# A change to a kernel

A Trainium2 kernel in Tile. Each change is traced through the code before it is run; then its result is given, and at the end why.

## The inputs

From the reference program:

~~~python
D_MODEL = 1024
BATCH = 1
SEQ = 1024
DEPTH = 1
MEM_LEN = 256
HEAD_DIM = 64
NSA_HEADS = 8
NSA_GROUPS = 2
NSA_HPG = NSA_HEADS // NSA_GROUPS
NSA_WIDTH = NSA_HEADS * HEAD_DIM
KV_WIDTH = NSA_GROUPS * HEAD_DIM
CMP_BLOCK = 32
CMP_STRIDE = 16
CMP_HIDDEN = 256
SLC_BLOCK = 64
SLC_TOPK = 16
WINDOW = 512
NSA_Q_BLOCK = 64
FORCE = 1e6
CONV_WIDTH = 512
CONV_KSIZE = 31
MEM_HEADS = 4
MEM_HEAD_DIM = 128
MEM_WIDTH = MEM_HEADS * MEM_HEAD_DIM
N_BRANCH = 3
D_FF = -(-8 * D_MODEL // (3 * 256)) * 256
IN_COLS = NSA_WIDTH + 6 * KV_WIDTH + 3 * NSA_HEADS + 2 * CONV_WIDTH + MEM_WIDTH + N_BRANCH * D_MODEL
RMS_EPS = 1e-6
LN_EPS = 1e-5
kernel_name = "nsa_conformer_memxattn_gated_hybrid"
_drawn_inputs = setup_inputs
def setup_inputs(seed: int = 0) -> dict:
    key = jax.random.key(seed)
    k = jax.random.split(key, 24)
    f32 = jnp.float32
    L = DEPTH
    def nrm(kk, shape, fan_in):
        return jax.random.normal(kk, shape, f32) * (fan_in ** -0.5)
    def gain(kk, shape):
        return 1.0 + 0.02 * jax.random.normal(kk, shape, f32)
    def small(kk, shape):
        return 0.01 * jax.random.normal(kk, shape, f32)
    return {
        "x": jax.random.normal(k[0], (BATCH, SEQ, D_MODEL), f32),
        "mem": jax.random.normal(k[1], (BATCH, MEM_LEN, D_MODEL), f32),
        "norm_mix": gain(k[2], (L, D_MODEL)),
        "w_in": nrm(k[3], (L, D_MODEL, IN_COLS), D_MODEL),
        "nsa_qk_norm": gain(k[4], (L, 4, HEAD_DIM)),
        "cmp_pos": 2.0 * small(k[5], (L, 2, CMP_BLOCK, HEAD_DIM)),
        "cmp_w1": nrm(k[6], (L, 2, CMP_BLOCK * HEAD_DIM, CMP_HIDDEN), CMP_BLOCK * HEAD_DIM),
        "cmp_w2": nrm(k[7], (L, 2, CMP_HIDDEN, HEAD_DIM), CMP_HIDDEN),
        "w_nsa_out": nrm(k[8], (L, NSA_WIDTH, D_MODEL), NSA_WIDTH),
        "conv_w": nrm(k[9], (L, CONV_KSIZE, 1, CONV_WIDTH), CONV_KSIZE),
        "conv_b": small(k[10], (L, CONV_WIDTH)),
        "conv_ln_g": gain(k[11], (L, CONV_WIDTH)),
        "conv_ln_b": small(k[12], (L, CONV_WIDTH)),
        "w_conv_out": nrm(k[13], (L, CONV_WIDTH, D_MODEL), CONV_WIDTH),
        "norm_mem": gain(k[14], (L, D_MODEL)),
        "w_mem_kv": nrm(k[15], (L, D_MODEL, 2 * MEM_WIDTH), D_MODEL),
        "mem_qk_norm": gain(k[16], (L, 2, MEM_HEAD_DIM)),
        "w_mem_out": nrm(k[17], (L, MEM_WIDTH, D_MODEL), MEM_WIDTH),
        "w_out": nrm(k[18], (L, D_MODEL, D_MODEL), D_MODEL),
        "norm_ffn": gain(k[19], (L, D_MODEL)),
        "w_gate": nrm(k[20], (L, D_MODEL, D_FF), D_MODEL),
        "w_up": nrm(k[21], (L, D_MODEL, D_FF), D_MODEL),
        "w_down": nrm(k[22], (L, D_FF, D_MODEL), D_FF),
    }
def setup_inputs(seed=0):
    import zlib
    import numpy as np
    out = dict(_drawn_inputs(seed))
    spreads = {}
    factors = {'norm_mix': 6.408,
     'nsa_qk_norm': 8.0,
     'cmp_pos': 31.723,
     'conv_b': 39.999,
     'conv_ln_g': 32.906,
     'conv_ln_b': 182.206,
     'norm_mem': 8.0,
     'mem_qk_norm': 8.0,
     'norm_ffn': 14.336}
    for name, (base, spread) in spreads.items():
        noise = np.random.default_rng([zlib.crc32(name.encode()), seed]).standard_normal(out[name].shape)
        drawn = base * np.exp(spread * noise) if base else spread * noise
        out[name] = __import__('jax').numpy.asarray(drawn.astype(out[name].dtype))
    for name, factor in factors.items():
        out[name] = (out[name] * factor).astype(out[name].dtype)
    return out
~~~

## The kernel

This version passes the check below. Parts that the changes do not touch are left out, as marked.

~~~python
from contextlib import ExitStack
import concourse.bass as bass
import concourse.tile as tile
from concourse import mybir
from concourse.masks import make_identity
from concourse._compat import with_exitstack
F32 = mybir.dt.float32
F32R = mybir.dt.float32r
BF16 = mybir.dt.bfloat16
AF = mybir.ActivationFunctionType
OP = mybir.AluOpType
AX = mybir.AxisListType
PSUM = bass.MemoryType.PSUM
DRAM = bass.MemoryType.DRAM
P = 128
S = 1024
D = 1024
NT = S // P
KT = D // P
FF = 2816
MEM = 256
NEG = -1.0e30
BIG = 3.0e38
RMS_EPS = 1e-6
LN_EPS = 1e-5
C_Q, C_KC, C_VC, C_KV, C_G, C_A, C_AG, C_QM, C_GM = 0, 512, 640, 768, 1280, 1304, 1816, 2328, 2840
TAPS = 31
FILL, TAP = 2000000, 1000000
ORDER = mybir.DependencyInfo(mybir.DependencyClass.NoSync, mybir.DependencyReason.DATA)
N_EARLY = 12
WB, LAG, SPREAD = 6, 4, 97
TAP_LEAD = 12
N_MAIN, N_W, N_F = 16, 3, 2
@with_exitstack
def hybrid_layer_kernel(
    ctx: ExitStack, tc, x, mem, norm_mix, w_in, nsa_qk_norm, cmp_pos, cmp_w1, cmp_w2, w_nsa_out,
    conv_w, conv_b, conv_ln_g, conv_ln_b, w_conv_out, norm_mem, w_mem_kv, mem_qk_norm, w_mem_out,
    w_out, norm_ffn, w_gate, w_up, w_down, out,
):
    nc = tc.nc
    x, mem, out = x[0], mem[0], out[0]
    w_in, w_mem_kv, w_out = w_in[0], w_mem_kv[0], w_out[0]
    w_gate, w_up, w_down = w_gate[0], w_up[0], w_down[0]
    cp = ctx.enter_context(tc.tile_pool(name="consts", bufs=1))
    slabs = ctx.enter_context(tc.tile_pool(name="slabs", bufs=N_MAIN))
    wsp = ctx.enter_context(tc.tile_pool(name="wsp", bufs=N_W))
    wfp = ctx.enter_context(tc.tile_pool(name="wfp", bufs=N_F))
    stage = ctx.enter_context(tc.tile_pool(name="stage", bufs=2))
    t4p = ctx.enter_context(tc.tile_pool(name="t4p", bufs=4))
    t2p = ctx.enter_context(tc.tile_pool(name="t2p", bufs=6))
    fstp = ctx.enter_context(tc.tile_pool(name="fstp", bufs=1))
    fzp = ctx.enter_context(tc.tile_pool(name="fzp", bufs=2))
    smp = ctx.enter_context(tc.tile_pool(name="smp", bufs=12))
    cnt = [3, 3, 1]
    psp = [ctx.enter_context(tc.tile_pool(name=f"psp{i}", bufs=c, space=PSUM)) for i, c in enumerate(cnt)]
    pfp = ctx.enter_context(tc.tile_pool(name="pfp", bufs=8 - sum(cnt), space=PSUM))
    drp = ctx.enter_context(tc.tile_pool(name="drp", bufs=1, space=DRAM))
    count = [0]
    def nm(s):
        count[0] += 1
        return f"{s}_{count[0]}"
    def slab(shape, dt=F32R):
        return slabs.tile([P] + shape, dt, tag="slab", name=nm("slab"))
    def wslab(shape, dt=F32R):
        return wsp.tile([P] + shape, dt, tag="wsl", name=nm("wsl"))
    def fslab(shape, dt=F32R):
        return wfp.tile([P] + shape, dt, tag="fsl", name=nm("fsl"))
    turn = [0, 0, 0]
    def anyslab(shape, dt=F32R):
        turn[0] += 1
        return (fslab if turn[0] % 5 in (2, 4) else wslab)(shape, dt)
    def t4(shape, dt=F32):
        return t4p.tile([P] + shape, dt, tag="t4", name=nm("t4"))
    def t2(shape, dt=F32, p=P):
        return t2p.tile([p] + shape, dt, tag="t2", name=nm("t2"))
    def small(n):
        if n > 8:
            return smp.tile([P, n], F32, tag="smw", name=nm("smw"), bufs=3)
        return smp.tile([P, n], F32, tag="sm", name=nm("sm"))
    order = [i for j in range(max(cnt)) for i, c in enumerate(cnt) if j < c]
    def bank(shape, dt=F32, p=P, at=None):
        if at is None:
            turn[1] += 1
            at = order[turn[1] % len(order)]
        return psp[at].tile([p] + shape, dt, tag=f"ps{at}", name=nm("ps"))
    def fbank(shape, dt=F32, p=P):
        return pfp.tile([p] + shape, dt, tag="pf", name=nm("pf"))
    def anybank(shape, dt=F32, p=P):
        turn[2] += 1
        j = turn[2] % 8
        return fbank(shape, dt, p) if j == 7 else bank(shape, dt, p, order[j])
    def const(shape, dt, name, p=P):
        return cp.tile([p] + shape, dt, tag=name, name=name)
    class low:
        def __init__(self, by):
            self.by = by
        def __enter__(self):
            self.was = tc.cur_priority
            tc.cur_priority = self.was + self.by
        def __exit__(self, *a):
            tc.cur_priority = self.was
    def sub(eng, o, a, b):
        eng.tensor_tensor(o, a, b, op=OP.subtract)
    def split(hi, lo, src, eng=None):
        m = nc.scalar.copy(hi, src)
        return m, (eng or nc.vector).tensor_tensor(lo, src, hi.bitcast(F32), op=OP.subtract)
    roots = []
    def recip_rms(ss, n, eps, w):
        r = small(w)
        roots.append(nc.scalar.activation(r, ss, AF.Sqrt, scale=1.0 / n, bias=eps).ins)
        q = small(w)
        nc.vector.reciprocal(q, r)
        return q
    products = []
    def mm(o, a, b, start, stop):
        m = nc.tensor.matmul(o, a, b, start=start, stop=stop)
        n = 1
        for d in o.shape[1:]:
            n *= d
        products.append((m.ins, n if a.dtype == F32R else 4 * n))
        return m
    def mm3(o, ah, al, bh, bl, start, stop):
        first = mm(o, ah, bh, start, False)
        mm(o, ah, bl, False, False)
        mm(o, al, bh, False, stop)
        return first
    warm = small(1)
    nc.vector.memset(warm, 1.0)
    nc.scalar.activation(warm, warm, AF.Sqrt)
# ... lines 130 to 140 left out
    nc.gpsimd.affine_select(strip[:, 640:], strip[:, 640:], pattern=[[-1, P]], base=0, channel_multiplier=1,
                            compare_op=OP.is_ge, fill=NEG)
    cmask = const([NT, 64], BF16, "cmask")
    nc.gpsimd.memset(cmask, 0.0)
    nc.gpsimd.affine_select(cmask, cmask, pattern=[[P, NT], [-16, 64]], base=-31, channel_multiplier=1,
                            compare_op=OP.is_ge, fill=NEG)
    rowok = const([1], F32, "rowok")
    nc.gpsimd.memset(rowok, 1.0)
    nc.gpsimd.affine_select(rowok, rowok, pattern=[[0, 1]], base=-31, channel_multiplier=1,
                            compare_op=OP.is_ge, fill=0.0)
# ... lines 151 to 159 left out
    vcmp = const([2, P], F32R, "vcmp")
    zd = drp.tile([3, KT, P, S], F32, tag="zd", name="zd")
    ud = drp.tile([4, P, S], F32, tag="ud", name="ud")
    od = drp.tile([4, P, S], F32, tag="od", name="od")
    md = drp.tile([4, P, S], F32, tag="md", name="md")
    qraw = drp.tile([2, NT, P, 512], F32, tag="qraw", name="qraw")
    gcol = const([2 * KT], F32, "gcol")
    def follow(m, i, why):
        tc.add_manual_dep(m.ins, i.name, ORDER, reason=why)
    his = []
    def norm_row(v, after=None):
        ss = small(1)
        m = nc.scalar.activation(t2([D], BF16), v, AF.Square, accum_out=ss)
        if after is not None:
            follow(m, after, "squares between casts")
        r = recip_rms(ss, D, RMS_EPS, 1)
        nc.vector.tensor_scalar(v, v, r, None, op0=OP.mult)
    def turn_pair(src, g0, dests, after=None):
        for kp in range(4):
            b = turned_pair([src[:, tt, :] for tt in range(2)], kp, after)
            hi, lo = dests(kp)
            for kk in range(2):
                g = gcol[:, g0 + 2 * kp + kk:g0 + 2 * kp + kk + 1]
                his.append(nc.scalar.activation(hi[:, kk], b[:, kk], AF.Copy, scale=g).ins)
                nc.vector.scalar_tensor_tensor(lo[:, kk], b[:, kk], g, hi[:, kk].bitcast(F32), op0=OP.mult,
                                               op1=OP.subtract)
    def turned_pair(js, kp, after=None):
        b = bank([2, 256])
        for kk in range(2):
            k = 2 * kp + kk
            for tt in range(2):
                m = nc.tensor.transpose(b[:, kk, tt * P:(tt + 1) * P], js[tt][:, k * P:(k + 1) * P], ident)
                if after is not None:
                    follow(m, after, "tiles by turns with products")
        return b
    XN = [[None] * 4 for _ in range(2)]
    def xn(hl, k, half, a=0, b=512):
        return XN[half][k // 2][:, hl, k % 2, a:b]
    def rows2(src, r0):
        xs = slab([2, D], F32)
        for tt in range(2):
            nc.sync.dma_start(xs[:, tt, :], src[r0 + tt * P:r0 + (tt + 1) * P, :])
        return xs
    def rows_x(tp):
        for tt in range(2):
            norm_row(xin[tp][:, tt, :], his[-1] if tp else None)
    def turn_x(tp):
        half, q = tp // 2, tp % 2
        if q == 0:
            for kp in range(4):
                XN[half][kp] = slab([2, 2, 512])
        turn_pair(xin[tp], 0, lambda kp: tuple(XN[half][kp][:, hl, :, q * 256:(q + 1) * 256] for hl in range(2)),
                  products[-1][0] if tp else None)
    def unit(src, shape, alloc=wslab, eng=None, load=False):
        if alloc is fslab:
            st = fstp.tile([P] + shape, F32, tag="fst", name=nm("fst"))
        else:
            st = stage.tile([P] + shape, F32, tag="st", name=nm("st"))
        ld = nc.sync.dma_start(st, src)
        w = alloc([2] + shape)
        split(w[:, 0], w[:, 1], st, eng)
        return (w, ld.ins) if load else w
    def col_unit(w, c0, n=P, alloc=wslab, eng=None, load=False):
        return unit(w[:, c0:c0 + n].rearrange("(k p) c -> p k c", p=P), [w.shape[0] // P, n], alloc, eng,
                    load)
    def row_units(w, c0, alloc=wslab, eng=None):
        return [unit(w[u * 512:(u + 1) * 512, c0:c0 + 256].rearrange("(k p) c -> p k c", p=P), [4, 256], alloc, eng)
                for u in range(2)]
    def chan_proj(w, half, act=xn, n=P, alloc=bank):
        o = alloc([512])
        for k in range(KT):
            mm3(o[:n], w[:, 0, k, :], w[:, 1, k, :], act(0, k, half), act(1, k, half), k == 0, k == KT - 1)
        return o
    def tok_proj(ws, tp, act=xn, alloc=bank, between=None):
        o = alloc([2, 256])
        for tt in range(2):
            if tt == 1 and between is not None:
                between()
            t = 2 * tp + tt
            half, a = t // 4, (t % 4) * P
            for k in range(KT):
                w = ws[k // 4]
                mm3(o[:, tt, :], act(0, k, half, a, a + P), act(1, k, half, a, a + P), w[:, 0, k % 4, :],
                    w[:, 1, k % 4, :], k == 0, k == KT - 1)
        return o
    def wide_unit(w, c0, u, alloc=wslab):
        st = stage.tile([P, 2, 512], F32, tag="st", name=nm("st"))
        nc.sync.dma_start(st, wide_rows(w, c0, u))
        if alloc is t4:
            w_ = (t4([2, 512], F32R), t4([2, 512], F32R))
        else:
            w_ = alloc([2, 2, 512])
            w_ = (w_[:, 0], w_[:, 1])
        split(w_[0], w_[1], st)
        return w_
    def wide_rows(w, c0, u):
        return w[u * 256:(u + 1) * 256, c0:c0 + 512].rearrange("(k p) c -> p k c", p=P)
# ... lines 257 to 270 left out
    def queries(ws, t, j, stat):
        h = stat.shape[2]
        ps = wide_proj(ws, t)
        raw, sq = t2([512]), t2([h, 512 // h])
        m = nc.scalar.copy(raw, ps)
        if j == 0:
            follow(m, roots[-1], "behind the next rows' roots")
        nc.sync.dma_start(qraw[j, t], raw)
        nc.scalar.activation(sq, ps.rearrange("p (h d) -> p h d", h=h), AF.Square)
        nc.vector.tensor_reduce(stat[:, t, :], sq, axis=AX.X, op=OP.add)
    def stat_rms(stat):
        nc.scalar.activation(stat, stat, AF.Sqrt, scale=stat.shape[2] / 512.0, bias=RMS_EPS)
        nc.vector.reciprocal(stat, stat)
    def heads_norm(v, qn):
        a, h, d = v.shape[1:]
        sq = t2([a, h, d])
        nc.scalar.activation(sq, v, AF.Square)
        ss = small(a * h)
        nc.vector.tensor_reduce(ss, sq.rearrange("p a h d -> p (a h) d"), axis=AX.X, op=OP.add)
        r = recip_rms(ss, d, RMS_EPS, a * h)
        rb = r.rearrange("p (a h) -> p a h", a=a)[:, :, :, None].to_broadcast([P, a, h, d])
        nc.vector.tensor_tensor(qn, v, rb, op=OP.mult)
    def gain_mul(t, g):
        a, h, d = t.shape[1:]
        nc.vector.tensor_tensor(t, t, g[:, None, None, :].to_broadcast([P, a, h, d]), op=OP.mult)
# ... lines 296 to 344 left out
    def tap(ct, s):
        u, acc = U[ct][:, 0], U[ct][:, 1]
        if s == 0:
            return nc.vector.tensor_scalar(acc, u, cw[:, ct, 30:31], cw[:, ct, 31:32], op0=OP.mult, op1=OP.add)
        return nc.vector.scalar_tensor_tensor(acc[:, s:], u[:, :S - s], cw[:, ct, 30 - s:31 - s], acc[:, s:],
                                              op0=OP.mult, op1=OP.add)
# ... lines 351 to 363 left out
    st = stage.tile([P, KT, 24], F32, tag="st", name=nm("st"))
# ... lines 365 to 382 left out
    def compress_in(kind, c0):
# ... lines 384 to 393 left out
        AB = slab([2, 8, 2, 64], F32)
        A, B = AB[:, 0], AB[:, 1]
# ... lines 396 to 401 left out
    def compress(kind, A, B):
# ... lines 403 to 413 left out
        return hT
    def compress_out(kind, hT, after=None):
        o = bank([64])
        for j in range(2):
# ... lines 418 to 433 left out
        nc.scalar.copy(vcmp[64:], vcmp[:64].bitcast(F32))
    def turn_keys(cat, after):
        b = bank([P], F32R)
        follow(nc.tensor.transpose(b, cat.rearrange("p a d -> p (a d)"), identr), after, "turned behind products")
        nc.vector.tensor_copy(klast[:, :, 0:64], b.rearrange("p (g c) -> p g c", g=2).bitcast(F32))
# ... lines 439 to 446 left out
    MN = [slab([2, 4, 256]) for _ in range(2)]
    turn_pair(xs, KT, lambda kp: tuple(MN[kp // 2][:, hl, 2 * (kp % 2):2 * (kp % 2) + 2, :] for hl in range(2)))
    def mn(hl, k, half, a, b):
        return MN[k // 4][:, hl, k % 4, a:b]
    KM = slab([2, 4, 256])
    VM = slab([2, 2, 512])
    for hp in range(2):
# ... lines 454 to 465 left out
    for hp in range(2):
# ... lines 467 to 469 left out
    def mem_qT(hp, tp):
# ... lines 471 to 480 left out
        QM = t4([2, 2, 256], F32R)
        split(QM[:, 0], QM[:, 1], b)
        return QM
    def mem_softmax(hp, tp, QM):
        pm = t4([2, 2, 256])
        mx, nb, den, rec = small(4), small(4), small(4), small(4)
# ... lines 487 to 495 left out
        for tt in range(2):
            for h in range(2):
                j = 2 * tt + h
                nc.scalar.activation(pm[:, tt, h, :], bs[tt][:, h, :], AF.Exp, scale=msc, bias=nb[:, j:j + 1],
                                     accum_out=den[:, j:j + 1])
        nc.vector.reciprocal(rec, den)
        for tt in range(2):
            for h in range(2):
                j = 2 * tt + h
                nc.gpsimd.tensor_scalar(pm[:, tt, h, :], pm[:, tt, h, :], rec[:, j:j + 1], 1.0,
                                        op0=OP.mult, op1=OP.mult)
        return pm
    def mem_out(hp, tp, pm, after=None):
        pts = []
        for mb in range(2):
            b = bank([2, 256])
            for h in range(2):
                for tt in range(2):
                    m = nc.tensor.transpose(b[:, h, tt * P:(tt + 1) * P], pm[:, tt, h, mb * P:(mb + 1) * P], ident)
                    if after is not None:
                        follow(m, after, "last tiles behind the next products")
            ph, pl = t2([2, 256], F32R), t2([2, 256], F32R)
            split(ph, pl, b)
            pts.append((ph, pl))
        o = bank([2, 256])
        for h in range(2):
            hh = 2 * hp + h
# ... lines 523 to 529 left out
    def mem_attention(hp, ws):
        QM, pm = {0: mem_qT(hp, 0)}, {}
        for tp in range(5):
            if tp < 3:
                QM[tp + 1] = mem_qT(hp, tp + 1)
            if tp < 4:
                pm[tp] = mem_softmax(hp, tp, QM[tp])
                queries(ws, 4 * hp + tp, 1, rqn)
            if 0 < tp < 4 or tp == 4 and hp == 0:
                mem_out(hp, tp - 1, pm[tp - 1])
        return pm[3]
    ws = [wide_unit(w_in, C_Q, u, alloc=slab if u == 3 else wslab) for u in range(4)]
    mem_attention(0, ws)
    pm3 = mem_attention(1, ws)
    stat_rms(rqn)
    KSW = [slab([2, S]) for _ in range(2)]
    nc.vector.tensor_copy(KSW[0][:, :, 0:64], klast[:, :, 0:64].bitcast(F32))
    def key_cols(s, t):
        if s == 1:
            return KSW[1][:, :, t * P:(t + 1) * P]
        return klast if t == NT - 1 else KSW[0][:, :, 64 + t * P:64 + (t + 1) * P]
    VSW = [slab([NT, 2, P]) for _ in range(2)]
    ws = [wide_unit(w_in, C_KV, u, alloc=t4 if u == 3 else wslab) for u in range(4)]
    def keys(t, cat):
        b = bank([2, 2, P], F32R)
        for j in range(4):
            nc.tensor.transpose(b[:, j // 2, j % 2, :], cat[:, j].rearrange("p a d -> p (a d)"), identr)
        for s in range(2):
            nc.vector.tensor_copy(key_cols(s, t), b[:, s].bitcast(F32))
    last = None
    for t in range(NT):
        v = wide_proj(ws, t).rearrange("p (s a g d) -> p s a g d", s=2, a=2, g=2)
        if t == 0:
            mem_out(1, 3, pm3, products[-1][0])
        kn = t2([2, 2, 64])
        heads_norm(v[:, :, 0], kn)
        nc.vector.tensor_tensor(kn, kn, gn[:, 2:4, None, :].to_broadcast([P, 2, 2, 64]), op=OP.mult)
        cat = t2([4, 2, 64], F32R)
        split(cat[:, :, 0, :], cat[:, :, 1, :], kn.rearrange("p s g d -> p (s g) d"))
        for s in range(2):
            split(VSW[s][:, t, :, 0:64], VSW[s][:, t, :, 64:128], v[:, s, 1])
        if last is not None:
            keys(t - 1, last)
        last = cat
    keys(NT - 1, last)
    with low(TAP):
        along = products[first_tap:]
        total, run, j = sum(n for _, n in along), 0, 0
        for m, n in along:
            while j < len(taps) and run * (len(taps) + TAP_LEAD) >= j * total:
                tc.add_manual_dep(tap(*taps[j]).ins, m.name, ORDER, reason="taps along the projections")
                j += 1
            run += n
    for ct in range(4):
        nc.sync.dma_start(ud[ct], U[ct][:, 1])
    def balanced(n):
        return [n] if n <= 4 else [n - n // 2, n // 2]
    def softmax_tail(i, g, br, h0, den, tiles):
        n = len(tiles)
        rec = small(n)
        nc.vector.reciprocal(rec, den)
        if br == 0 and i == 0:
            nc.vector.tensor_scalar(rec, rec, rowok, None, op0=OP.mult)
        for h in range(n):
            c0 = (4 * g + h0 + h) * 3 + br
            nc.gpsimd.tensor_scalar(tiles[h], tiles[h], rec[:, h:h + 1], gsb[:, i, c0:c0 + 1], op0=OP.mult, op1=OP.mult)
    QS, OB, QN, PC, anchors = {}, {}, {}, {}, []
    def load_q(i):
        QN[i] = t2([8, 64])
        nc.sync.dma_start(QN[i].rearrange("p h d -> p (h d)"), qraw[1, i])
        nc.vector.tensor_tensor(QN[i], QN[i], rqn[:, i, :, None].to_broadcast([P, 8, 64]), op=OP.mult)
    def chunks(i, br):
        if br == 2:
            k0, out = max(0, i - 4), []
            for n in balanced(i + 1 - k0):
                out.append((KSW[1], k0 * P, 0, n))
                k0 += n
            return out
        front = i + 1 if i < 3 else (2 if i < 5 else 3)
        out, at = [(KSW[0], 0, 64, front)], front
        while at < min(i + 1, NT - 1):
            n = min(i + 1, NT - 1) - at
            out.append((KSW[0], 64 + at * P, 0, n))
            at += n
        if i == NT - 1:
            out.append((klast, 0, 0, 1))
        return out
    def scores(i, g, br, hp):
        if br == 1 and hp == 0:
            if g == 0 and i + 1 < NT:
                load_q(i + 1)
            qd = t2([4, 2, 64])
            nc.gpsimd.tensor_tensor(qd, QN[i][:, 4 * g:4 * g + 4, None, :].to_broadcast([P, 4, 2, 64]),
                                    gn[:, 0, None, None, :].to_broadcast([P, 4, 2, 64]), op=OP.mult)
            b = bank([4, P], at=1)
            for h in range(4):
                nc.tensor.transpose(b[:, h, :], qd[:, h].rearrange("p a d -> p (a d)"), ident)
            QT = stage.tile([P, 2, 4, P], F32R, tag="st", name=nm("qt"))
            split(QT[:, 0], QT[:, 1], b)
            QS[(i, g)] = QT
            pc = t2([4, 64])
            PC[(i, g)] = [pc[:, h, :] for h in range(4)]
        QT, short = QS[(i, g)], PC[(i, g)]
        nb = i + 1 - (0 if br == 1 else max(0, i - 4))
        turn[0] += 1
        pt = (wslab if turn[0] % 5 < 3 else slab)([2, S], F32)
        tiles = [pt[:, h, :nb * P] for h in range(2)]
        mn_, den = small(8), small(4)
        parts = chunks(i, br)
        for h in range(2):
            hh = 2 * hp + h
            o, last = 0, None
            for ci, (K, c0, lead, n) in enumerate(parts):
                w = lead + n * P
                b = bank([512], at=0)[:, :w]
                mm(b, QT[:, 0, hh, :], K[:, g, c0:c0 + w], True, False)
                mm(b, QT[:, 1, hh, :], K[:, g, c0:c0 + w], False, True)
                if lead:
                    a_ = mn_[:, 6 + h:7 + h]
                    nc.vector.tensor_tensor_reduce(short[hh], b[:, :lead], cmask[:, i, :], op0=OP.add, op1=OP.min,
                                                   scale=-0.125, scalar=BIG, accum_out=a_)
                    nc.scalar.activation(short[hh], short[hh], AF.Exp, scale=-1.0, bias=a_,
                                         accum_out=den[:, 2 + h:3 + h])
                if ci == len(parts) - 1:
                    m = strip[:, 768 - n * P:]
                elif br == 2:
                    m = strip[:, :n * P]
                else:
                    m = strip[:, P:(n + 1) * P]
                acc = mn_[:, 3 * h + ci:3 * h + ci + 1]
                nc.vector.tensor_tensor_reduce(tiles[h][:, o:o + n * P], b[:, lead:], m, op0=OP.add, op1=OP.min,
                                               scale=-0.125, scalar=BIG if last is None else last, accum_out=acc)
                last = acc
                o += n * P
            nc.scalar.activation(tiles[h], tiles[h], AF.Exp, scale=-1.0, bias=last, accum_out=den[:, h:h + 1])
        if br == 1:
            softmax_tail(i, g, 0, 2 * hp, den[:, 2:4], short[2 * hp:2 * hp + 2])
        softmax_tail(i, g, br, 2 * hp, den[:, 0:2], tiles)
        return tiles
    def values(u, tiles):
        i, g, br, hp = u
        if br == 0:
            OB[0] = bank([4, P], at=2)
        o = OB[0]
        if br == 0:
            b = bank([4, P], at=1)
            for h in range(4):
                nc.tensor.transpose(b[:64, h, :], tiles[h], ident)
            pt = t2([4, P], F32R)
            split(pt[:64], pt[64:], b[:64])
            m = mm(o.rearrange("p h q -> p (h q)"), vcmp[:, g, :], pt.rearrange("p h q -> p (h q)"), True, False)
            anchors.append((3, m.ins))
            return
        V = VSW[br - 1]
        k0 = 0 if br == 1 else max(0, i - 4)
        nb = i + 1 - k0
        oh = o[:, 2 * hp:2 * hp + 2, :].rearrange("p h q -> p (h q)")
        for j0 in range(0, nb, 2):
            js = range(j0, min(j0 + 2, nb))
            b = bank([2, 2, P], at=1)
            pt = t4([2, 2, 2 * P], F32R)
            for j in js:
                for h in range(2):
                    nc.tensor.transpose(b[:, j - j0, h, :], tiles[h][:, j * P:(j + 1) * P], ident)
            n = len(js)
            bv = b.rearrange("p j h q -> p j (h q)")
            split(pt[:, 0, :n], pt[:, 1, :n], bv[:, :n])
            for j in js:
                for hl in range(2):
                    m = mm(oh, V[:, k0 + j, g, :], pt[:, hl, j - j0, :], False,
                           br == 2 and hp == 1 and j == nb - 1 and hl == 1)
        anchors.append((WB + nb, m.ins))
        if br == 2 and hp == 1:
            bot = t2([2, 2, P], p=64)
            nc.scalar.copy(bot, o[64:128].rearrange("p (a b) q -> p a b q", b=2))
            oT = t2([2, P])
            for par in range(2):
                nc.vector.tensor_tensor(oT[par * 64:(par + 1) * 64],
                                        o[0:64].rearrange("p (a b) q -> p a b q", b=2)[:, :, par, :],
                                        bot[:, :, par, :], op=OP.add)
            nc.sync.dma_start(od[2 * g:2 * g + 2, :, i * P:(i + 1) * P].rearrange("h p t -> p h t"), oT)
    load_q(0)
    ahead = []
    for i in range(NT):
        for g in range(2):
            for br, hp in ((1, 0), (1, 1), (2, 0), (2, 1)):
                if len(ahead) >= LAG:
                    for u_ in ahead.pop(0):
                        values(*u_)
                now = [((i, g, br, hp), scores(i, g, br, hp))]
                if (br, hp) == (1, 0):
                    now.insert(0, ((i, g, 0, 0), PC[(i, g)]))
                ahead.append(now)
    for us_ in ahead:
        for u_ in us_:
            values(*u_)
    late = (3 * KT - N_EARLY) * 2 * KT
    total = sum(w_ for w_, _ in anchors)
    spread, run = [], 0
    for w_, ins in anchors:
        run += w_
        while len(spread) < min(late, late * run * 100 // (total * SPREAD)):
            spread.append(ins)
    with low(FILL):
        for n_ in range(3 * KT):
            b_, d_ = n_ // KT, n_ % KT
            w = col_unit(w_in, C_GM + b_ * D + d_ * P, alloc=fslab,
                         eng=nc.vector if n_ < N_EARLY else nc.gpsimd)
            for h_ in range(2):
                ps = fbank([512])
                for k in range(KT):
                    first = mm3(ps, w[:, 0, k, :], w[:, 1, k, :], xn(0, k, h_), xn(1, k, h_), k == 0, k == KT - 1)
                    j = ((n_ - N_EARLY) * 2 + h_) * KT + k
                    if j >= 0:
                        tc.add_manual_dep(first.ins, spread[j].name, ORDER, reason="spread over the attention")
                z = fzp.tile([P, 512], F32, tag="fz", name=nm("fz"))
                nc.scalar.copy(z, ps)
                nc.sync.dma_start(zd[b_, d_, :, h_ * 512:(h_ + 1) * 512], z)
    def layer_norm(units):
        U = [slab([2, S], F32) for _ in range(4)]
        for ct in range(4):
            nc.sync.dma_start(U[ct][:, 1], ud[ct])
        def sum4(part):
            for a, b_ in ((0, 1), (2, 3), (0, 2)):
                i0 = U[a][:, part] if (a, b_) != (0, 2) else U[0][:, 0]
                i1 = U[b_][:, part] if (a, b_) != (0, 2) else U[2][:, 0]
                nc.vector.tensor_tensor(U[a][:, 0], i0, i1, op=OP.add)
                yield
        halves = [slice(half * 512, (half + 1) * 512) for half in range(2)]
        yield from sum4(1)
        for c in halves:
            pm_ = anybank([512])
            mm(pm_, ones, U[0][:, 0, c], True, True)
            for ct in range(4):
                nc.vector.tensor_tensor(U[ct][:, 1, c], U[ct][:, 1, c], pm_, op=OP.subtract)
# ... lines 765 to 769 left out
        for c in halves:
            pv = anybank([512])
            mm(pv, ones, U[0][:, 0, c], True, True)
            rs = t2([512])
            nc.scalar.activation(rs, pv, AF.Sqrt, scale=1.0, bias=LN_EPS)
            nc.vector.reciprocal(rs, rs)
            yield
            for ct in range(4):
                nc.vector.tensor_tensor(U[ct][:, 1, c], U[ct][:, 1, c], rs, op=OP.mult)
                if ct % 2:
                    yield
        for ct in range(4):
            nc.scalar.activation(U[ct][:, 0], U[ct][:, 1], AF.Silu, scale=cw[:, ct, 32:33], bias=cw[:, ct, 33:34])
            w = slab([2, S])
            split(w[:, 0], w[:, 1], U[ct][:, 0])
            units.append(w)
            yield
    acc = [slab([2, S], F32) for _ in range(4)]
    MG = [[None] * 4 for _ in range(2)]
    branches = ((2, w_mem_out), (0, w_nsa_out), (1, w_conv_out))
    nxt, conv = [unit(md[k], [S], alloc=slab) for k in range(4)], []
    steps = layer_norm(conv)
    for n_, (br, wt) in enumerate(branches):
        ins = nxt
        for dp in range(4):
            w = unit(wt[0, :, dp * 256:(dp + 1) * 256].rearrange("(k p) c -> p k c", p=P), [4, 256], alloc=anyslab)
            if dp == 2 and n_ == 0:
                nxt = [unit(od[k], [S], alloc=slab) for k in range(4)]
            elif n_ == 1:
                nxt = conv
            for d_ in (2 * dp, 2 * dp + 1):
                for _ in range(n_ + 1):
                    next(steps, None)
                wc = (d_ % 2) * P
                zz = t4([S])
                nc.sync.dma_start(zz, zd[br, d_])
                nc.scalar.activation(zz, zz, AF.Sigmoid)
                for half in range(2):
# ... lines 808 to 820 left out
                    if n_ == 2:
# ... lines 822 to 824 left out
                        split(m[:, 0, d_ % 2, :], m[:, 1, d_ % 2, :], a)
    def mg(hl, k, half, a, b):
        return MG[half][k // 2][:, hl, k % 2, a:b]
    hd = drp.tile([4, P, 2, D], F32, tag="hd", name="hd")
    FH = FF // P // 2
    ad = drp.tile([FF // P, P, S], F32, tag="ad", name="ad")
    ads = drp.tile([4, FH, P, 512], F32, tag="ads", name="ads")
    def emit_act(f, half, a):
        nc.sync.dma_start(ad[f][:, half * 512:(half + 1) * 512], a)
    def left_low(f, a0, a1):
        s_ = t2([512])
        sub(nc.gpsimd, s_, a0, a1)
        nc.sync.dma_start(ads[2, f], s_)
    def left_high(f, a0, a1):
        k = f - FH
        s_ = slab([4, 512], F32)
        nc.sync.dma_start(s_[:, 0], ad[k][:, 512:])
        nc.sync.dma_start(s_[:, 1], ad[k][:, :512])
        nc.gpsimd.tensor_tensor(s_[:, 0], a1, s_[:, 0], op=OP.add)
        sub(nc.gpsimd, s_[:, 1], s_[:, 0], s_[:, 1])
        sub(nc.gpsimd, s_[:, 2], a0, s_[:, 1])
        nc.sync.dma_start(ads[0, k], s_[:, 0])
        nc.sync.dma_start(ads[1, k], s_[:, 1])
        nc.sync.dma_start(ads[3, k], s_[:, 2])
    def gate_up(f):
        return [col_unit(w, f * P, alloc=anyslab) for w in (w_gate, w_up)]
    def plain(f, half, w):
        pg = chan_proj(w[0], half, alloc=anybank)
        s_ = t2([512])
        nc.scalar.activation(s_, pg, AF.Silu)
        pu = chan_proj(w[1], half, alloc=anybank)
        nc.vector.tensor_tensor(s_, pu, s_, op=OP.mult)
        emit_act(f, half, s_)
        return s_
    T = [[None] * 2 for _ in range(4)]
    raw, held, last = [None, None], [[], []], []
    def sb_fz():
        return fzp.tile([P, 2, 256], F32, tag="fz", name=nm("fz"))
    js = [[None] * 2 for _ in range(4)]
    def scale_h(t):
        ss = small(1)
        nc.vector.tensor_tensor(ss, sq2[t][:, 0:1], sq2[t][:, 1:2], op=OP.add)
        r = recip_rms(ss, D, RMS_EPS, 1)
        js[t // 2][t % 2] = t4([D])
        nc.vector.scalar_tensor_tensor(js[t // 2][t % 2], H[t // 2][:, t % 2, :], r, gff, op0=OP.mult, op1=OP.mult)
    def norm_h(tp):
# ... lines 871 to 875 left out
        at = []
        def turned(kp):
            b = turned_pair(js[tp], kp)
            at.append(split(XN[half][kp][:, 0, :, c], XN[half][kp][:, 1, :, c], b))
            return b
        def keep(n, j, v, c=c):
            if T[n][j] is None:
                T[n][j] = slab([2, 2, 512])
            two = split(T[n][j][:, 0, :, c], T[n][j][:, 1, :, c], v)
            if last:
                for pair_ in last:
                    for m, behind in zip(two, pair_):
                        tc.add_manual_dep(m.ins, behind.ins.name, ORDER, reason="sums' parts behind the rows'")
# ... lines 889 to 915 left out
    H = [None] * 4
    gff = fstp.tile([P, D], F32, tag="fst", name="gff")
    nc.sync.dma_start(gff, norm_ffn.to_broadcast([P, D]))
    sq2 = [small(2) for _ in range(NT)]
    def out_units(c):
        return [unit(w_out[u * 256:(u + 1) * 256, c * 512:(c + 1) * 512].rearrange("(k p) c -> p k c", p=P), [2, 512],
                     alloc=anyslab) for u in range(4)]
    nxt = out_units(0)
    for c in range(2):
# ... lines 925 to 928 left out
        for t in range(NT):
            tp, tt = t // 2, t % 2
            half, a = t // 4, (t % 4) * P
            if c == 0 and tt == 0:
                H[tp] = slab([2, D], F32)
            xr = t2([512])
            nc.sync.dma_start(xr, x[t * P:(t + 1) * P, cs])
# ... lines 936 to 940 left out
            h = H[tp][:, tt, cs]
            nc.vector.tensor_tensor(h, ps, xr, op=OP.add)
            nc.scalar.activation(xr, h, AF.Square, accum_out=sq2[t][:, c:c + 1])
            if c == 1:
                if t == NT - 1:
                    w0.append(col_unit(w_up, 0, alloc=anyslab, eng=nc.gpsimd))
                scale_h(t)
                if tt == 1:
# ... lines 949 to 956 left out
    def pieces(f):
        st = []
        for w in (w_gate, w_up):
            r = stage.tile([P, 2, 4, P], F32, tag="st", name=nm("st"))
            nc.sync.dma_start(r, w[:, f * P:(f + 1) * P].rearrange("(u k p) c -> p u k c", p=P, u=2))
            st.append(r)
        g, u = st
        s12, s34 = t4([2, 4, P]), t4([2, 4, P])
        gp = nc.gpsimd
        gp.tensor_tensor(s12[:, 0], u[:, 0], u[:, 1], op=OP.add)
        sub(gp, s12[:, 1], s12[:, 0], g[:, 0])
        sub(gp, s34[:, 0], g[:, 0], u[:, 0])
        sub(gp, s34[:, 1], g[:, 1], s12[:, 1])
        if f % 2 == 0:
            A, S12, S34 = (wslab([2, 2, 4, P]) for _ in range(3))
            U = fstp.tile([P, 2, 4, P], F32R, tag="fst", name=nm("u2"))
            U = (U[:, 0], U[:, 1])
        else:
            A, S12, S34 = (al([2, 2, 4, P]) for al in (fslab, fslab, slab))
            U = tuple(fzp.tile([P, 4, P], F32R, tag="fz", name=nm("u2")) for _ in range(2))
        split(A[:, 0], A[:, 1], g)
        split(S12[:, 0], S12[:, 1], s12)
        split(U[0], U[1], u[:, 1])
        split(S34[:, 0], S34[:, 1], s34)
        return A, S12, S34, U
    def product(w, o):
        ps = anybank([512])
        for k in range(4):
            mm3(ps, w(0, k), w(1, k), o(0, k), o(1, k), k == 0, k == 3)
        return ps
    def seven(f, A, S12, S34, U):
        def wt(t, n_):
            return lambda hl, k: t[:, hl, n_, k, :]
        def xb(half, u):
            return lambda hl, k: xn(hl, 4 * u + k, half)
        def ts(n_):
            return lambda hl, k: T[n_][k // 2][:, hl, k % 2, :]
        def plus(o, a_, b_):
            nc.vector.tensor_tensor(o, a_, b_, op=OP.add)
        p1, c11, u4, c22, c21 = (t2([512]) for _ in range(5))
        nc.scalar.copy(p1, product(wt(A, 0), xb(0, 0)))
        plus(c11, product(wt(A, 1), xb(0, 1)), p1)
        nc.scalar.activation(c11, c11, AF.Silu)
        plus(p1, product(wt(S12, 1), ts(1)), p1)
        p5 = product(wt(S12, 0), ts(0))
        plus(u4, p5, p1)
        plus(u4, product(wt(S34, 1), xb(1, 1)), u4)
        nc.scalar.activation(u4, u4, AF.Silu)
        plus(p1, product(wt(S34, 0), ts(2)), p1)
        plus(c22, p5, p1)
        nc.gpsimd.tensor_tensor(u4, u4, c22, op=OP.mult)
        emit_act(f, 1, u4)
        plus(c21, product(lambda hl, k: U[hl][:, k, :], ts(3)), p1)
        nc.gpsimd.tensor_tensor(c11, c11, c21, op=OP.mult)
        emit_act(f, 0, c11)
        (left_low if f < FH else left_high)(f, c11, u4)
    w = pieces(1)
    for f in range(1, FF // P):
        nxt = pieces(f + 1) if f + 1 < FF // P else None
        seven(f, *w)
        w = nxt
    cols = [slice(0, 512), slice(512, 1024)]
    chain = [slab([2, 2, 512], F32) for _ in range((FH + 1) // 2)]
    pools = ([0, 0, 0, 2], [1, 1, 1, None])
    X, Y = [[fbank([512]) if i is None else bank([512], at=i) for i in at] for at in pools]
    H = [slab([2, D], F32) for _ in range(4)]
    def ch(k):
        return chain[k // 2][:, k % 2]
    def src2():
        turn[0] += 1
        if turn[0] % 3:
            return t4([2, 512])
        return stage.tile([P, 2, 512], F32, tag="st", name=nm("st"))
    def wq(k, kh, dh):
        f = kh * FH + k
        return w_down[f * P:(f + 1) * P, cols[dh]]
    def aq(k, th, kh):
        return ad[kh * FH + k][:, cols[th]]
    def pair(dst, left, right):
        nc.sync.dma_start(dst[:, 0], left)
        nc.sync.dma_start(dst[:, 1], right)
        return dst
    def one(src):
        r = t2([512])
        nc.sync.dma_start(r, src)
        return r
    def p1(k):
        if k in (3, 5, 7, 9):
            tp = (k - 3) // 2
            nc.sync.dma_start(H[tp], hd[tp])
        return pair(src2(), aq(k, 0, 0), wq(k, 0, 0))
    def p5(k):
        c = pair(ch(k), ads[0, k], wq(k, 0, 1))
        sub(nc.vector, c[:, 1], c[:, 1], one(wq(k, 0, 0)))
        return c
    def p6(k):
        c = ch(k)
        nc.sync.dma_start(c[:, 0], ads[1, k])
        sub(nc.vector, c[:, 1], one(wq(k, 1, 1)), c[:, 1])
        return c
    def p3(k):
        return pair(src2(), ads[3, k], wq(k, 1, 1))
    def p7(k):
        c = pair(src2(), ads[2, k], wq(k, 1, 1))
        sub(nc.vector, c[:, 1], c[:, 1], one(wq(k, 0, 1)))
        return c
    def p2(k):
        return pair(src2(), aq(k, 0, 1), wq(k, 1, 0))
    def p4(k):
        c = pair(src2(), aq(k, 1, 1), wq(k, 1, 0))
        sub(nc.vector, c[:, 1], c[:, 1], ch(k)[:, 1])
        return c
    def product(B, srcs, start, last=False):
        def operand(k):
            s_ = srcs(k)
            o = anyslab([2, 2, 512])
            split(o[:, 0], o[:, 1], s_)
            return o
        def run(k, t, o):
            r = slice(t * P, (t + 1) * P)
            ah, al, bh, bl = o[:, 0, 0, r], o[:, 1, 0, r], o[:, 0, 1], o[:, 1, 1]
            for j, (a_, b_) in enumerate(((ah, bh), (ah, bl), (al, bh))):
                nc.tensor.matmul(B[t], a_, b_, start=start and k == 0 and j == 0, stop=k == FH - 1 and j == 2,
                                 skip_group_check=True)
        n_last = 4 if last else 0
        for k in range(FH - n_last):
            o = operand(k)
            for t in range(4):
                run(k, t, o)
        if last:
            rest = [(k, operand(k)) for k in range(FH - n_last, FH)]
            for t in range(4):
                for k, o in rest:
                    run(k, t, o)
    def into(B, th, dh, final):
        for t in range(4):
            tp = 2 * (t // 2) + th
            h = H[tp][:, t % 2, cols[dh]]
            nc.vector.tensor_tensor(h, B[t], h, op=OP.add)
            if final:
                r0 = tp * 256 + t % 2 * P
                nc.sync.dma_start(out[r0:r0 + P, cols[dh]], h)
    product(X, p1, True)
    into(X, 0, 0, False)
    product(Y, p5, True)
    into(Y, 1, 1, False)
    product(X, p6, False)
    into(X, 0, 1, False)
    product(Y, p3, False)
    into(Y, 0, 1, True)
    product(X, p7, False)
    into(X, 1, 1, True)
    product(Y, p2, True)
    into(Y, 0, 0, True)
    product(X, p4, False, True)
    into(X, 1, 0, True)
_INS = ["x", "mem", "norm_mix", "w_in", "nsa_qk_norm", "cmp_pos", "cmp_w1", "cmp_w2", "w_nsa_out", "conv_w", "conv_b",
        "conv_ln_g", "conv_ln_b", "w_conv_out", "norm_mem", "w_mem_kv", "mem_qk_norm", "w_mem_out", "w_out",
        "norm_ffn", "w_gate", "w_up", "w_down"]
_OUTS = [((1, 1024, 1024), "float32")]
def kernel(**inputs):
# ... lines 1118 to 1124 left out
    for name in _INS:
        a = _np.ascontiguousarray(inputs[name])
        arrays[f"in_{name}_dram"] = a
        args.append(nc.dram_tensor(f"in_{name}_dram", a.shape, _mybir.dt.from_np(a.dtype), kind="ExternalInput").ap())
    for i, (shape, dtype) in enumerate(_OUTS):
        dt = _mybir.dt.from_np(_np.dtype(dtype))
        args.append(nc.dram_tensor(f"out_{i}_dram", shape, dt, kind="ExternalOutput").ap())
# ... lines 1132 to 1136 left out
~~~

## The check

Each version is built for the chip and then run in the instruction-level simulator with its race detector on. The run must end, and the outputs must be finite and agree with the reference within bounds. A version can fail by a data race, a semaphore race, a deadlock, NaN or inf, wrong values, a read of memory that it has not written, or a refusal by the build. The simulator fills memory that was never written with NaN and refuses most reads of bytes that still belong to an earlier tile. Tile gives a tile its slot at its first write; tiles of one tag take their slots in the order in which the code first writes them, while other ready work may be reordered; a deadlock over slots is found when the kernel is built.

## Change 1, to the kernel above

~~~diff
--- before.py
+++ after.py
@@ -28,7 +28,7 @@
 FILL, TAP = 2000000, 1000000
 ORDER = mybir.DependencyInfo(mybir.DependencyClass.NoSync, mybir.DependencyReason.DATA)
 N_EARLY = 12
-WB, LAG, SPREAD = 6, 4, 97
+WB, LAG, SPREAD = 6, 6, 97
 TAP_LEAD = 12
 N_MAIN, N_W, N_F = 16, 3, 2
 @with_exitstack
@@ -51,7 +51,7 @@
     fstp = ctx.enter_context(tc.tile_pool(name="fstp", bufs=1))
     fzp = ctx.enter_context(tc.tile_pool(name="fzp", bufs=2))
     smp = ctx.enter_context(tc.tile_pool(name="smp", bufs=12))
-    cnt = [3, 3, 1]
+    cnt = [3, 2, 2]
     psp = [ctx.enter_context(tc.tile_pool(name=f"psp{i}", bufs=c, space=PSUM)) for i, c in enumerate(cnt)]
     pfp = ctx.enter_context(tc.tile_pool(name="pfp", bufs=8 - sum(cnt), space=PSUM))
     drp = ctx.enter_context(tc.tile_pool(name="drp", bufs=1, space=DRAM))
@@ -584,16 +584,12 @@
         nc.sync.dma_start(ud[ct], U[ct][:, 1])
     def balanced(n):
         return [n] if n <= 4 else [n - n // 2, n // 2]
-    def softmax_tail(i, g, br, h0, den, tiles):
-        n = len(tiles)
-        rec = small(n)
-        nc.vector.reciprocal(rec, den)
-        if br == 0 and i == 0:
-            nc.vector.tensor_scalar(rec, rec, rowok, None, op0=OP.mult)
-        for h in range(n):
+    def softmax_tail(i, g, br, h0, rec, tiles):
+        for h in range(2):
             c0 = (4 * g + h0 + h) * 3 + br
             nc.gpsimd.tensor_scalar(tiles[h], tiles[h], rec[:, h:h + 1], gsb[:, i, c0:c0 + 1], op0=OP.mult, op1=OP.mult)
-    QS, OB, QN, PC, anchors = {}, {}, {}, {}, []
+    QS, OB, QN, PC, WT, anchors, behind = {}, {}, {}, {}, {}, [], []
+    wd = drp.tile([2 * NT, 20, 32, 4, P], F32, tag="wd", name="wd")
     def load_q(i):
         QN[i] = t2([8, 64])
         nc.sync.dma_start(QN[i].rearrange("p h d -> p (h d)"), qraw[1, i])
@@ -615,7 +611,7 @@
             out.append((klast, 0, 0, 1))
         return out
     def scores(i, g, br, hp):
-        if br == 1 and hp == 0:
+        if br == 2 and hp == 0:
             if g == 0 and i + 1 < NT:
                 load_q(i + 1)
             qd = t2([4, 2, 64])
@@ -627,14 +623,19 @@
             QT = stage.tile([P, 2, 4, P], F32R, tag="st", name=nm("qt"))
             split(QT[:, 0], QT[:, 1], b)
             QS[(i, g)] = QT
+        if br == 1 and hp == 0:
             pc = t2([4, 64])
             PC[(i, g)] = [pc[:, h, :] for h in range(4)]
-        QT, short = QS[(i, g)], PC[(i, g)]
+        QT = QS[(i, g)]
         nb = i + 1 - (0 if br == 1 else max(0, i - 4))
-        turn[0] += 1
-        pt = (wslab if turn[0] % 5 < 3 else slab)([2, S], F32)
-        tiles = [pt[:, h, :nb * P] for h in range(2)]
-        mn_, den = small(8), small(4)
+        if br == 1:
+            short = PC[(i, g)]
+            pt = slab([2, S], F32)
+            tiles = [pt[:, h, :nb * P] for h in range(2)]
+        else:
+            pt = wslab([2 * S], F32)
+            tiles = [pt[:, h * nb * P:(h + 1) * nb * P] for h in range(2)]
+        mn_, den, rec = small(8), small(4), small(4)
         parts = chunks(i, br)
         for h in range(2):
             hh = 2 * hp + h
@@ -657,32 +658,78 @@
                 else:
                     m = strip[:, P:(n + 1) * P]
                 acc = mn_[:, 3 * h + ci:3 * h + ci + 1]
-                nc.vector.tensor_tensor_reduce(tiles[h][:, o:o + n * P], b[:, lead:], m, op0=OP.add, op1=OP.min,
-                                               scale=-0.125, scalar=BIG if last is None else last, accum_out=acc)
+                peak = nc.vector.tensor_tensor_reduce(
+                    tiles[h][:, o:o + n * P], b[:, lead:], m, op0=OP.add, op1=OP.min, scale=-0.125,
+                    scalar=BIG if last is None else last, accum_out=acc)
                 last = acc
                 o += n * P
             nc.scalar.activation(tiles[h], tiles[h], AF.Exp, scale=-1.0, bias=last, accum_out=den[:, h:h + 1])
+        n = 4 if br == 1 else 2
+        nc.vector.reciprocal(rec[:, :n], den[:, :n])
         if br == 1:
-            softmax_tail(i, g, 0, 2 * hp, den[:, 2:4], short[2 * hp:2 * hp + 2])
-        softmax_tail(i, g, br, 2 * hp, den[:, 0:2], tiles)
+            if i == 0:
+                nc.vector.tensor_scalar(rec[:, 2:4], rec[:, 2:4], rowok, None, op0=OP.mult)
+            softmax_tail(i, g, 0, 2 * hp, rec[:, 2:4], short[2 * hp:2 * hp + 2])
+        softmax_tail(i, g, br, 2 * hp, rec[:, 0:2], tiles)
+        for f_ in behind:
+            f_(peak.ins)
+        behind.clear()
+        if br == 2:
+            behind.append(lambda after: turn_window(i, g, hp, nb, pt, after))
         return tiles
+    def turn_window(i, g, hp, nb, pt, after):
+        full = min(nb, 4)
+        if hp == 0:
+            WT[(i, g)] = [(wslab([16, 4, 32], F32)[:, :4 * full], 0, full)]
+            if nb > 4:
+                t5 = pt[:, 2 * nb * P:2 * nb * P + 512].rearrange("p (n h q) -> p n h q", h=4, q=32)
+                WT[(i, g)].append((t5, 4, 1))
+        both = pt[:, :2 * nb * P].rearrange("p (h n k) -> p n h k", h=2, k=32)
+        for T_, j0, n in WT[(i, g)]:
+            follow(nc.vector.transpose(T_[:, :, 2 * hp:2 * hp + 2, :], both[:, 4 * j0:4 * (j0 + n)]), after,
+                   "turned behind the next maxima")
+        if hp == 1:
+            for T_, j0, n in WT[(i, g)]:
+                for a in range(4):
+                    nc.sync.dma_start(
+                        wd[2 * i + g, 4 * j0:4 * (j0 + n), :, a, :].rearrange("n k q -> k n q"),
+                        T_[32 * a:32 * a + 32].rearrange("p n h q -> p n (h q)"))
+    def window_values(i, g, part):
+        k0 = max(0, i - 4)
+        nb = i + 1 - k0
+        if part == 0:
+            OB[(i, g)] = bank([4, P], at=2)
+        o = OB[(i, g)].rearrange("p h (a q) -> p h a q", a=4)
+        pairs = list(range(0, nb, 2))
+        cut = (len(pairs) + 1) // 2
+        for j0 in (pairs[:cut] if part == 0 else pairs[cut:]):
+            n = min(2, nb - j0)
+            lo, hi = t4([2, 4, 4, 32], F32R), t4([2, 4, 4, 32], F32R)
+            nc.sync.dma_start(lo[:, :n].bitcast(F32).rearrange("p j a h q -> p j (a h q)"),
+                              wd[2 * i + g, 4 * j0:4 * (j0 + n)].rearrange("(j b) k a q -> (b k) j (a q)", b=4))
+            split(hi[:, :n], lo[:, :n], lo[:, :n].bitcast(F32))
+            for j in range(n):
+                for hl, t_ in enumerate((hi, lo)):
+                    m = mm(o, VSW[1][:, k0 + j0 + j, g, :], t_[:, j].rearrange("p a h q -> p h a q"),
+                           j0 == 0 and j == 0 and hl == 0, False)
+        if part == 0 or len(pairs) > 1:
+            anchors.append((WB + nb, m.ins))
     def values(u, tiles):
         i, g, br, hp = u
-        if br == 0:
-            OB[0] = bank([4, P], at=2)
-        o = OB[0]
+        if br == 2:
+            window_values(i, g, hp)
+            return
+        o = OB[(i, g)]
         if br == 0:
             b = bank([4, P], at=1)
             for h in range(4):
                 nc.tensor.transpose(b[:64, h, :], tiles[h], ident)
             pt = t2([4, P], F32R)
             split(pt[:64], pt[64:], b[:64])
-            m = mm(o.rearrange("p h q -> p (h q)"), vcmp[:, g, :], pt.rearrange("p h q -> p (h q)"), True, False)
+            m = mm(o.rearrange("p h q -> p (h q)"), vcmp[:, g, :], pt.rearrange("p h q -> p (h q)"), False, False)
             anchors.append((3, m.ins))
             return
-        V = VSW[br - 1]
-        k0 = 0 if br == 1 else max(0, i - 4)
-        nb = i + 1 - k0
+        nb = i + 1
         oh = o[:, 2 * hp:2 * hp + 2, :].rearrange("p h q -> p (h q)")
         for j0 in range(0, nb, 2):
             js = range(j0, min(j0 + 2, nb))
@@ -696,10 +743,10 @@
             split(pt[:, 0, :n], pt[:, 1, :n], bv[:, :n])
             for j in js:
                 for hl in range(2):
-                    m = mm(oh, V[:, k0 + j, g, :], pt[:, hl, j - j0, :], False,
-                           br == 2 and hp == 1 and j == nb - 1 and hl == 1)
+                    m = mm(oh, VSW[0][:, j, g, :], pt[:, hl, j - j0, :], False,
+                           hp == 1 and j == nb - 1 and hl == 1)
         anchors.append((WB + nb, m.ins))
-        if br == 2 and hp == 1:
+        if hp == 1:
             bot = t2([2, 2, P], p=64)
             nc.scalar.copy(bot, o[64:128].rearrange("p (a b) q -> p a b q", b=2))
             oT = t2([2, P])
@@ -712,7 +759,7 @@
     ahead = []
     for i in range(NT):
         for g in range(2):
-            for br, hp in ((1, 0), (1, 1), (2, 0), (2, 1)):
+            for br, hp in ((2, 0), (2, 1), (1, 0), (1, 1)):
                 if len(ahead) >= LAG:
                     for u_ in ahead.pop(0):
                         values(*u_)
@@ -1017,7 +1064,7 @@
         w = nxt
     cols = [slice(0, 512), slice(512, 1024)]
     chain = [slab([2, 2, 512], F32) for _ in range((FH + 1) // 2)]
-    pools = ([0, 0, 0, 2], [1, 1, 1, None])
+    pools = ([0, 0, 0, 2], [1, 1, 2, None])
     X, Y = [[fbank([512]) if i is None else bank([512], at=i) for i in at] for at in pools]
     H = [slab([2, D], F32) for _ in range(4)]
     def ch(k):
~~~

### Trace

1. Hunks in order.
 - `LAG` goes from 4 to 6. `cnt` goes from [3,3,1] to [3,2,2], so PSUM tags ps0/ps1/ps2 hold 3/2/2 banks and `pf` keeps 1.
 - `softmax_tail` receives a ready `rec`. New names are `WT`, `behind` and the DRAM tile `wd` [16,20,32,4,128].
 - `scores`: the query block moves to (2,0). `pt` is a `slab` for br 1 and a flat `wslab` for br 2, and `turn[0]` is no longer advanced.
 - One reciprocal covers `rec[:, :n]`. Closures in `behind` run after the next unit's maxima.
 - `turn_window` (VectorE transpose, DMAs to `wd`) and `window_values` (DMAs back into t4, split, matmuls) are new.
 - `values` keys `OB` by (i,g), and start/stop flags move. Unit order is (2,0),(2,1),(1,0),(1,1). `Y` banks become [1,1,2,None].

2. PSUM. `order` becomes [0,1,2,0,1,2,0], a ring of seven over 3+2+2 banks; with `pf` it is eight. Does the end fit? `X` takes ps0 three times and ps2 once; `Y` takes ps1 twice, ps2 once and `pf` once. That is 3/2/2/1, exactly the counts. In attention, scores use ps0, query and weight transposes ps1, `OB` ps2. `OB` of group G is allocated when unit (2,0) is popped, after (1,1) of G-1 has been popped, so two banks suffice.

3. Lag by hand. With group number G, (2,0) is unit 4G. At unit 4G the pop is unit 4(G-2)+2, that is br 0 and (1,0) of G-2. At 4G+1 it is (1,1) of G-2, at 4G+2 (2,0) of G-1, at 4G+3 (2,1) of G-1. `OB[(i,g)]` is set at part 0, before parts 1, br 0 and (1,x) read it. `PC` of all four heads is filled at (1,0) and (1,1), before br 0 is popped four units after (1,1)'s entry was made. The final loop over `ahead` keeps this order.

4. Is `behind` flushed with the right variables? The lambda closes over locals of one `scores` call. (2,0)'s closure runs inside scores (2,1), (2,1)'s inside (1,0), and br 1 appends none, so nothing is left at i=7, g=1. `wd` of G is therefore written in code at unit 4G+2, and first read at 4G+6.

5. wsl has 3 slots. First writes run pt(2,0), pt(2,1), WT, in that order, because WT's first transpose follows (2,1)'s `peak`. The next pt(2,0) needs a free slot; the first one is released after hp 0's transposes and, when nb=5, the `t5` DMAs issued at hp 1. Those follow only `peak` of (1,0), earlier in code. `peak` needs a slab, so is there a cycle through slabs?

6. Slabs: `XN` 8, `KSW` 2, `VSW` 2, leaving 4 of 16. At (1,0) of G, all br 1 values of G-2 are popped, so 3 are live with its own; at (1,1) 4 are live. It fits. `U` may still hold slabs at G=0; it is freed by taps and the `ud` DMA, which depend on projections, not on attention. The allocation of `U` is not printed here. No cycle appears.

7. t2 has 6 slots. At g=1, unit (2,0): QN[i], QN[i+1], pc of G-2, pc of G-1 and br 0's `pt` make 5. At (2,1): two QN, one pc, `bot`, `oT` make 5. t4 has 4: `lo` and `hi` per pair, each 2·4·4·32·4 = 4096 bytes, equal to [2,2,256]. `sm` tiles are short lived.

8. Indices of `turn_window`, nb=1: `both` is [128, 4, 2, 32], WT view [128, 4, 4, 32], halves 0:2 and 2:4 written by hp 0 and 1. For nb=5: full=4 fills 16 blocks, and `t5` occupies `pt` elements 1280 to 1792 of 2048, beyond both heads' 1280, fully written by both hp. The 32×32 block transpose that the Trainium skill gives VectorE turns partition 32a+q, column k into partition 32a+k, column q. All four quadrants are in place, which matches the DMA per `a` into `wd[.., n, k, a, (h q)]`. The fp32 three-dimension form is not described; the block order n, h agrees on both sides.

9. Reading back: "(j b) k a q -> (b k) j (a q)" gives partition 32b+k = key within the 128 block, and a, h, q along it. b and k merge since b's step is 32·512. Rows 4j0 to 4(j0+n) all lie within the 4nb written. For n=1 only `lo[:, :1]` is read. The DRAM tile's write and read are ordered by Tile's tracking.

10. `split(hi, lo, lo.bitcast(F32))` overwrites `lo` elementwise after `hi` is copied; Tile orders the WAR. The last writer of `lo` before the matmul has an F32R output, so the remainder is proper. Both operands lie at partition 0.

11. Accumulation. The Trainium skill says that `first_mm` clears bits over the whole bank of the written quadrants. The first window matmul starts over all 512 columns ("p a h q -> p h a q" matches o's h, a, q), and everything after has start False. br 0 now adds, after window parts in issue order on TensorE. Parts: nb=1 or 2 has cut=1 and part 1 is empty; the guard `part == 0 or len(pairs) > 1` avoids an unset `m`. The read of `o` follows hp==1 of br 1, the last contributor.

12. Softmax. For br 1, `den[:, 0:4]` is complete: columns 2+h come from the lead chunk, present for every i. For br 2 only two columns are inverted. `rowok` still applies to i=0, columns 2:4. `rec[:, 2:4]` is indexed 0 and 1 with h0=2hp, as before. GpSimd touches SBUF only.

13. Fill anchors. Both window parts and both br 1 parts append in code order; run reaches total, so `late*100//97` covers `late`. Fill uses fsl, fst, fz and pf, so attention never waits on it for a slot of these tags.

14. `turn[0]` loses 64 steps, shifting phases by 4 mod 5 and 1 mod 3. Any five consecutive `anyslab` calls at one constant step, 1 or 2, still take three wsl and two fsl; the last product's four live operands fit in any phase. `src2` tiles are consumed at once. The unseen part of `norm_h` rests on no phase visible here.

15. Weighing: slots, banks, indices and flags all close. The riskiest new access is the strided VectorE transpose into WT and its return through `wd`; the rearranges in `turn_window` and `window_values` agree, and the first read follows the last write by four units. A residual doubt is how the builder treats the multi-dimension fp32 transpose and the DMA into a bitcast F32R tile. The forecast is a pass.

Verdict before the run: it passes the check (chance of passing: 83 in 100).

### Result

The version passed the check. It also gave the right result on a Trainium2 chip.

## Why change 1 passed

A near version deadlocked:

~~~text
DeadlockException: Deadlock detected!
Tile st_2334_13690 (needed by I-13691, InstDMACopy from kernel.py::1082) is waiting for a slot of tag 'st' of pool 'stage' (bufs=2); all of that tag's slots are held by st_2322_13582, st_2328_13636.
Tile t4_2332_13672 (needed by I-13673, InstDMACopy from kernel.py::1082) is waiting for a slot of tag 't4' of pool 't4p' (bufs=4); all of that tag's slots are held by t4_2320_13564, t4_2324_13600, t4_2326_13618, t4_2330_13654.
Tile ps_2248_12915 (needed by I-13141, InstMatmult from kernel.py::1125) is waiting for a slot of tag 'ps1' of pool 'psp1' (bufs=2); all of that tag's slots are held by ps_2246_12913, ps_2247_12914.
[cut]
~~~

From that version to this one (the hunks that bear on the fault; 5 others are left out):

~~~diff
--- before.py
+++ after.py
@@ -1064,5 +1065,5 @@
     cols = [slice(0, 512), slice(512, 1024)]
     chain = [slab([2, 2, 512], F32) for _ in range((FH + 1) // 2)]
-    pools = ([0, 0, 0, 2], [1, 1, 1, None])
+    pools = ([0, 0, 0, 2], [1, 1, 2, None])
     X, Y = [[fbank([512]) if i is None else bank([512], at=i) for i in at] for at in pools]
     H = [slab([2, D], F32) for _ in range(4)]
~~~

The tight place is PSUM at the end. `cnt = [3, 2, 2]` gives ps1 two banks, and all eight accumulators of `X` and `Y` are live together, because the later products reuse the banks. `pools = ([0, 0, 0, 2], [1, 1, 2, None])` asks for three ps0, two ps1, two ps2 and one `pf`: exactly the eight banks.

The near version kept `[1, 1, 1, None]`, so `Y` asked for three ps1 banks of two. Its message says so: ps_2248 waits for tag 'ps1' (bufs=2), held by ps_2246 and ps_2247, for an InstMatmult. Three consecutive names fit `Y[0]`, `Y[1]`, `Y[2]`. The holders are used through `into(Y, 0, 0, True)`, and their later matmuls need operands for which no slot comes free while the stopped matmuls on the third bank still have to read the earlier operands, so no ps1 slot comes free either. The 'st' and 't4' waiters are likely followers: operands loaded behind the stopped product.

The rule comes from the code and the message: tiles of one tag live at once may not exceed its `bufs`. Before the change `cnt = [3, 3, 1]` gave ps1 three banks, which protected `[1, 1, 1, None]`. The five other differing hunks are not printed here, and the message points to none of them; their separate effect is not shown.

The trace in hindsight. The forecast was right. Step 2 decided it: its "exactly the counts" for `X` and `Y` is the line the near version lacked.

Step 3: "four units after (1,1)'s entry was made" is false. (1,1) of G is unit 4G+3 and br 0 of G is popped at 4G+8, five units later. The order still holds.

Step 7: "make 5" is false for unit (2,0): `qd` is also a t2 tile, so the tiles named and `qd` come to six, which still fits `bufs=6`.

Step 13: "Both window parts" append is false for i=0 and i=1. There nb is 1 or 2, `pairs` has one entry, and the guard `part == 0 or len(pairs) > 1` skips part 1. `run` still reaches `total`, so the conclusion holds.

Step 15 ranks the transpose as riskiest; the near failure was in step 2's banks. The pass, on simulator and chip, settles the doubt about the fp32 transpose and the DMA into the bitcast tile. Steps 6 and 14 touch left-out lines (`U`, `norm_h`).

To carry over. When a change redistributes PSUM banks between pool tags, recount every explicit tag list later in the kernel whose tiles stay live together, and compare each tag's count with its new `bufs`.
